# A change to a kernel

A Trainium2 kernel in raw Bass. Each change is traced through the code before it is run; then its result is given, and at the end why.

## The inputs

From the reference program:

~~~python
D_MODEL = 1024
BATCH = 1
SEQ = 2048
DEPTH = 2
CHUNK = 64
HEAD_DIM = 64
RMS_EPS = 1e-6
ATTN_SCALE = HEAD_DIM ** -0.5
A_HEADS = 4
A_V_DIM = 2 * HEAD_DIM
A_QK = A_HEADS * 2 * HEAD_DIM
A_WIDTH = A_HEADS * A_V_DIM
A_Q_BLOCK = 128
B_HEADS = 8
B_KV_HEADS = 2
B_GROUP = B_HEADS // B_KV_HEADS
B_WIDTH = B_HEADS * HEAD_DIM
B_KV = B_KV_HEADS * HEAD_DIM
WINDOW = 128
WINDOW_CHUNKS = WINDOW // CHUNK
T5_BUCKETS = 32
T5_MAX_DIST = 128
C_HEADS = 16
C_WIDTH = C_HEADS * HEAD_DIM
C_LEFT_CHUNKS = 8
C_BAND = (C_LEFT_CHUNKS + 1) * CHUNK
C_REL_CLIP = 128
EVEN_SIZES = (A_QK, A_QK, A_WIDTH, A_WIDTH, B_WIDTH, B_KV, B_KV, B_WIDTH)
EVEN_IN = 2 * A_QK + 2 * A_WIDTH + 2 * B_WIDTH + 2 * B_KV
EVEN_OUT = A_WIDTH + B_WIDTH
ODD_IN = 4 * C_WIDTH
N_EVEN = (DEPTH + 1) // 2
N_ODD = DEPTH // 2
kernel_name = 'chunk_causal_hybrid_diffattn_swa_chunkattn'
_drawn_inputs = setup_inputs
def setup_inputs(seed: int = 0) -> dict:
    key = jax.random.key(seed)
    ks = jax.random.split(key, 12)
    def nrm(k, shape, scale):
        return jax.random.normal(k, shape, jnp.float32) * scale
    return {
        'x': nrm(ks[0], (BATCH, SEQ, D_MODEL), 1.0),
        'norm_g': 1.0 + nrm(ks[1], (DEPTH, D_MODEL), 0.02),
        'final_g': 1.0 + nrm(ks[2], (D_MODEL,), 0.02),
        't5_table': nrm(ks[3], (T5_BUCKETS, A_HEADS + B_HEADS), 0.2),
        'w_in_even': nrm(ks[4], (N_EVEN, D_MODEL, EVEN_IN), D_MODEL ** -0.5),
        'w_out_even': nrm(ks[5], (N_EVEN, EVEN_OUT, D_MODEL), EVEN_OUT ** -0.5),
        'lam_params': nrm(ks[6], (N_EVEN, 4, HEAD_DIM), 0.1),
        'subln_g': 1.0 + nrm(ks[7], (N_EVEN, A_V_DIM), 0.02),
        'sinks': nrm(ks[8], (N_EVEN, B_HEADS), 0.5),
        'w_in_odd': nrm(ks[9], (N_ODD, D_MODEL, ODD_IN), D_MODEL ** -0.5),
        'w_out_odd': nrm(ks[10], (N_ODD, C_WIDTH, D_MODEL), C_WIDTH ** -0.5),
        'c_rel_bias': nrm(ks[11], (N_ODD, C_HEADS, 2 * C_REL_CLIP + 1), 0.2),
    }
def setup_inputs(seed=0):
    import zlib
    import numpy as np
    out = dict(_drawn_inputs(seed))
    spreads = {}
    factors = {'norm_g': 4.019, 'final_g': 7.758, 'subln_g': 8.0, 'sinks': 64.0, 'c_rel_bias': 7.612}
    for name, (base, spread) in spreads.items():
        noise = np.random.default_rng([zlib.crc32(name.encode()), seed]).standard_normal(out[name].shape)
        drawn = base * np.exp(spread * noise) if base else spread * noise
        out[name] = jnp.asarray(drawn.astype(out[name].dtype))
    for name, factor in factors.items():
        out[name] = (out[name] * factor).astype(out[name].dtype)
    return out
~~~

## The kernel

This version passes the check below. Parts that the changes do not touch are left out, as marked.

~~~python
from contextlib import ExitStack
import concourse.bass as bass
from concourse import mybir
F32 = mybir.dt.float32
F32R = mybir.dt.float32r
ALU = mybir.AluOpType
ACT = mybir.ActivationFunctionType
AX = mybir.AxisListType
P = 128
SEQ, D = 2048, 1024
KC = D // P
TILES = SEQ // P
BLK = 512
NBLK = SEQ // BLK
TPB = BLK // P
HD = 64
EPS = 1e-6
SCALE = HD ** -0.5
A_HEADS, B_HEADS, B_GROUP, C_HEADS = 4, 8, 4, 16
# ... lines 20 to 25 left out
REL = 383
# ... lines 27 to 51 left out
class Stage:
    def __init__(self, nc, ctx, name, before=None):
        self.nc, self.ctx, self.name, self.before = nc, ctx, name, before
# ... lines 55 to 58 left out
    def sb(self, name, shape, dt=F32):
        return self.ctx.enter_context(self.nc.sbuf_tensor(f"{self.name}_{name}", shape, dt))
    def ps(self, name, shape):
        return self.ctx.enter_context(self.nc.psum_tensor(f"{self.name}_{name}", shape, F32))
    def sem(self, name):
        self.semaphores.append(self.ctx.enter_context(self.nc.semaphore(f"{self.name}_{name}")))
# ... lines 65 to 67 left out
def project(nc, before, name, keep, x_dram, g_dram, w_dram, w_loaded, blocks, slabs, scr, held, ahead, src=None, ready=None):
    with ExitStack() as ctx:
        st = Stage(nc, ctx, name, before)
        norm = g_dram is not None
        HK, HT = KC // 2, BLK
# ... lines 73 to 129 left out
        QUADS = ((0, 0), (1, 1), (1, 0), (0, 1))
        def tile_of(b):
            q, side = divmod(b, 2)
            p, q = divmod(q, PAIRS)
# ... lines 134 to 197 left out
        def block_of(n):
            e, quad = divmod(n, 4)
            p, s = divmod(e, N)
            rows, cols = QUADS[quad]
            return blocks[2 * slabs[s] + cols], p * 2 * HT + rows * HT
# ... lines 203 to 220 left out
        block = ctx.enter_context(nc.Block())
# ... lines 222 to 327 left out
        def _(sp):
# ... lines 329 to 369 left out
            def spread_row(r):
                sp.wait_ge(rows_stored, 48)
                one = scr[("row_a", "row_b", "row_c")[r]][0:1, 0:1]
                heads = (A_HEADS, B_HEADS, C_HEADS)[r]
                rows = bass.AP(tensor=one.tensor, offset=one.offset, ap=[[REL, heads], [0, P], [1, REL]])
                sp.dma_start(scr[("skew_a", "skew_b", "skew_c")[r]][:, :, 0:REL], rows).then_inc(rows_spread, 16)
# ... lines 376 to 404 left out
            for e in range(G):
                p, s = divmod(e, N)
# ... lines 407 to 430 left out
        def _(act):
# ... lines 432 to 444 left out
            def high(q, o):
# ... lines 446 to 448 left out
                nc.scalar.activation(a_hi[o][:, :, tokens_of(q)], bank_of(q, o)[:, :, :], ACT.Copy).then_inc(cast, 1)
# ... lines 450 to 455 left out
            def cast_weights(e, k):
# ... lines 457 to 463 left out
                nc.scalar.activation(w_hi[:, k, :, :], w_source(e, k), ACT.Copy).then_inc(w_cast, 1)
            def leave(n):
# ... lines 466 to 473 left out
                if kind == "v":
                    act.wait_ge(v_turned, v_index[n] + 1)
                    nc.scalar.activation(hi_out[:, buf, :].bitcast(F32), turned[v_index[n] % 2][:, :, :].rearrange("p t c -> p (t c)"), ACT.Copy).then_inc(act_done, 1)
                    return
                act.wait_ge(taken, taken_at(n))
                if kind == "qk":
                    nc.scalar.activation(hi_out[:, buf, :], full_out[:, buf, :], ACT.Copy, scale=factor).then_inc(act_done, 1)
# ... lines 481 to 498 left out
            nc.scalar.activation(first_sum[:, :], acc[0][:, :], ACT.Copy).then_inc(copied, 1)
# ... lines 500 to 516 left out
            for e in range(1, G):
                p, s = divmod(e, N)
# ... lines 519 to 523 left out
                nc.scalar.activation(first_sum[:, :], acc[4 * e % 6][:, :], ACT.Copy).then_inc(copied, 1)
# ... lines 525 to 587 left out
        def _(dve):
# ... lines 589 to 685 left out
            def fill_row(row, tab, heads, part):
                runs = t5_runs()
                cut = (len(runs) + 1) // 2
                for start, length, b in (runs[:cut], runs[cut:])[part]:
                    last = nc.vector.tensor_copy(row[:, start:start + length], tab[:, b:b + 1].to_broadcast([heads, length]))
# ... lines 691 to 769 left out
            for e in range(1, G):
                p, s = divmod(e, N)
# ... lines 772 to 854 left out
        def _(pe):
# ... lines 856 to 909 left out
            def product(e, k):
                p, s = divmod(e, N)
# ... lines 912 to 976 left out
class FirstAhead:
    LOADED = 16 * 6
    SPARED = 16 * 12
    def __init__(self, nc, ctx, scr, low):
        self.scr, self.low = scr, low
        self.loaded = ctx.enter_context(nc.semaphore("first_ahead"))
    def load(self, eng, part, row, rows, slots):
        cols = slice(0, BLK)
        source = self.scr[part][row:row + 2 * HD, cols].rearrange("(m p) t -> p m t", p=HD)
        eng.dma_start(self.low[rows, slots, cols].bitcast(F32), source).then_inc(self.loaded, 16)
    def keys(self, eng):
        for part, rows in (("qh", slice(0, HD)), ("ql", slice(HD, P))):
            self.load(eng, part, A_W, rows, slice(0, 2))
# ... lines 990 to 995 left out
class BandAhead:
    COLS = 3 * NEAR
    LOADED = 16 * 4
    def __init__(self, nc, ctx, scr, whole):
        self.scr, self.whole = scr, whole
        self.loaded = ctx.enter_context(nc.semaphore("band_ahead"))
# ... lines 1002 to 1007 left out
def skewed(rows, first, heads):
    one = rows[first:first + 1, 0:1, P - 1:P]
    return bass.AP(tensor=one.tensor, offset=one.offset, ap=[[ROW - 1, P], [P * ROW, heads], [1, NEAR]])
def diff_attn(nc, before, keep, scr, ssq, share, after, ahead):
    with ExitStack() as ctx:
        st = Stage(nc, ctx, "a", before)
# ... lines 1014 to 1019 left out
        PART = 2 * BLK
# ... lines 1021 to 1027 left out
        out_t = st.sb("out_t", [P, 2, BLK])
# ... lines 1029 to 1037 left out
        turned = st.ps("turned", [P, 2, BLK])
        o_ps = [st.ps(f"o{i}", [P, P]) for i in range(2)]
# ... lines 1040 to 1044 left out
        stored = st.sems("stored", 2)
# ... lines 1046 to 1068 left out
        block = ctx.enter_context(nc.Block())
        def load_map(eng, h, m, n):
            cols = slice(n * BLK, (n + 1) * BLK)
# ... lines 1072 to 1079 left out
        def _(sp):
            def load(h):
                b = h % 2
                for n in range(NBLK):
                    cols = slice(n * BLK, (n + 1) * BLK)
# ... lines 1085 to 1092 left out
            for n in range(G // TPB):
                h, r = divmod(n, NBLK)
                sp.wait_ge(out_left, n + 1)
                sp.dma_start(scr["ot"][h * P:(h + 1) * P, r * BLK:(r + 1) * BLK], out_t[:, n % 2, :]).then_inc(stored[n % 2], 16)
# ... lines 1097 to 1102 left out
            for b in range(2):
                sp.wait_ge(stored[b], 16 * (G // TPB // 2))
# ... lines 1105 to 1119 left out
        def _(pe):
# ... lines 1121 to 1139 left out
            def by_halves(source, t, cols):
                for r in range(2):
                    rows = slice(r * HD, (r + 1) * HD)
                    last = nc.tensor.transpose(turned[:, r, t * HD:(t + 1) * HD], source[rows, cols], keep["ident"][rows, rows])
# ... lines 1144 to 1166 left out
            def pv(g, k):
# ... lines 1168 to 1176 left out
                for t in range(at, at + tiles):
                    last = nc.tensor.matmul(o_ps[g % 2][:, :], prob_t[:, g % 2, t * P:(t + 1) * P], v_sb[h % 2][:, t, :], start=t == 0, stop=t == i)
# ... lines 1179 to 1195 left out
        def _(dve):
# ... lines 1197 to 1228 left out
            def output(g):
# ... lines 1230 to 1233 left out
                nc.vector.tensor_scalar(out[:, g % SLOTS, :], o_ps[g % 2][:, :], inv_sum[:, g % 8, 0:1], None, ALU.mult).then_inc(out_done, 1)
# ... lines 1235 to 1248 left out
        def _(act):
# ... lines 1250 to 1255 left out
            def leave(g, k):
# ... lines 1257 to 1262 left out
                nc.scalar.activation(prob_t[:, g % 2, at * P:(at + tiles) * P].rearrange("p (t r q) -> p t r q", r=2, q=HD), turned[:, :, 0:tiles * HD].rearrange("p r (t q) -> p t r q", q=HD), ACT.Copy).then_inc(prob_t_done, 1)
            def out_leaves(n):
                act.wait_ge(out_turned, n + 1)
                if n >= 2:
                    act.wait_ge(stored[n % 2], 16 * (n // 2))
                nc.scalar.activation(out_t[:, n % 2, :].rearrange("p (t r q) -> p t r q", r=2, q=HD),
                                     turned[:, :, 0:TPB * HD].rearrange("p r (t q) -> p t r q", q=HD), ACT.Copy, scale=keep["sub_g"][:, 0:1]).then_inc(out_left, 1)
# ... lines 1270 to 1276 left out
            act.dma_start(v_sb[0][:, 0:TPB, :], scr["v0_a"][0:BLK, 0:P].rearrange("(t p) c -> p t c", p=P)).then_inc(head_loaded[0][0], 16)
# ... lines 1278 to 1294 left out
class SmallReady:
    def __init__(self, nc, ctx, keep, scr, share):
        self.nc, self.keep, self.scr, self.share = nc, keep, scr, share
        self.v_flat = ctx.enter_context(nc.sbuf_tensor("ready_v", [P, SEQ], F32))
        self.v_sb = self.v_flat[:, :].rearrange("p (h t d) -> p h t d", h=2, d=HD)
        self.bias = ctx.enter_context(nc.sbuf_tensor("ready_bias", [P, B_HEADS, NEAR], F32))
        self.loaded, self.keys_loaded, self.bias_loaded, self.masked = (
            ctx.enter_context(nc.semaphore(f"ready_{x}")) for x in ("loaded", "keys_loaded", "bias_loaded", "masked"))
# ... lines 1303 to 1317 left out
    def fill_bias(self, pool):
        nc, bias, masked = self.nc, self.bias, self.masked
        pool.dma_start(bias[:, :, 0:NEAR], skewed(self.scr["skew_b"], 0, B_HEADS)).then_inc(self.bias_loaded, 16)
        pool.wait_ge(self.bias_loaded, 16)
        nc.gpsimd.memset(bias[0:HD, :, NEAR - HD:NEAR], MASKED).then_inc(masked, 1)
        pool.wait_ge(masked, 1)
        nc.gpsimd.memset(bias[0:HD, :, 0:HD], MASKED).then_inc(masked, 1)
        pool.wait_ge(masked, 2)
        nc.gpsimd.memset(bias[HD:P, :, 0:P], MASKED).then_inc(masked, 1)
        pool.wait_ge(masked, 3)
class SecondReady:
    def __init__(self, nc, ctx, w_dram, w_loaded):
        self.x = ctx.enter_context(nc.sbuf_tensor("ready_x", [P, 2, D], F32, side="right"))
        self.w = ctx.enter_context(nc.sbuf_tensor("ready_w", [P, KC * SLAB], F32, side="right"))
        self.x_loaded = [ctx.enter_context(nc.semaphore(f"ready_x{i}")) for i in range(4)]
        self.w_v, self.w_loaded = w_dram.rearrange("(c p) n -> p c n", p=P), w_loaded
    def load_tiles(self, sp, tiles):
        for b, t in enumerate((TPB, 0)):
            sp.dma_start(self.x[:, b, :], tiles[t]).then_inc(self.x_loaded[b], 16)
    def load_weights(self, pool):
        pool.dma_start(self.w[:, :].rearrange("p (c n) -> p c n", c=KC), self.w_v[:, :, 0:SLAB]).then_inc(self.w_loaded, 16)
class OutputReady:
    def __init__(self, nc, ctx, name, scr, heads, blocks):
        def sb(what, shape):
            return ctx.enter_context(nc.sbuf_tensor(f"{name}_{what}", shape, F32, side="right"))
        self.nc, self.heads, self.earlier = nc, heads, KC - heads // 2
        self.o, self.g = ([blocks[2 * b + x].bitcast(F32).rearrange("p a (c t) -> p (a c) t", t=BLK) for b in range(2)] for x in (0, 1))
        self.wide = sb("wide", [P, 2, KC, P])
# ... lines 1346 to 1352 stand in the diff
            for buf, part in ((self.o[0], self.ot), (self.g[0], self.gt)):
                sp.dma_start(buf[:, :, i * P:(i + 1) * P], part[:, :, i * P:(i + 1) * P]).then_inc(self.tile_loaded[i], 16)
    def widen(self, t, rms):
        nc, n = self.nc, self.earlier
        if n:
            nc.gpsimd.tensor_copy(self.wide[:, t % 2, 0:n, :], rms[:, :, t:t + 1].to_broadcast([P, n, P])).then_inc(self.widened, 1)
        nc.gpsimd.tensor_copy(self.wide[:, t % 2, n:KC, :].rearrange("p c (h d) -> p (c h) d", d=HD),
                              self.inv_sums[:, :, t:t + 1].to_broadcast([P, self.heads, HD])).then_inc(self.widened, 1)
def band_attn(nc, before, name, keep, scr, heads, back, q_row, k_row, v_dram, skew, o_row, w_dram, w_loaded, w_hi, w_lo, post, share, ahead):
    with ExitStack() as ctx:
        st = Stage(nc, ctx, name, before)
        q_sb = [[share[4 * b + x] for x in range(2)] for b in range(2)]
        k_sb = [[share[4 * b + 2 + x] for x in range(2)] for b in range(2)]
        v_sb = st.sb("v", [P, 2, 2, TILES, HD])
        sums = post.sums
        WIDE = (back + 1) * P
        MAIN = 4
        bias = st.sb("bias", [P, 4, WIDE])
        prob = st.sb("prob", [P, 4, WIDE])
        prob_t = st.sb("prob_t", [P, 2, back + 1, 2, P])
        o_out = st.sb("o_out", [P, 2, BLK])
        neg_max = st.sb("neg_max", [P, 4])
        logits = [st.ps(f"logits{i}", [P, 2 * BLK]) for i in range(2)]
        END = BLK + NEAR
        turned = st.ps("turned", [P, 2, BLK])
        turned_far = st.ps("turned_far", [P, BLK])
        o_ps = st.ps("o", [P, BLK])
        HALVES = 2
# ... lines 1381 to 1387 left out
        qk_done, max_done, exp_done, pv_done, o_done = (
            st.sem(x) for x in ("qk_done", "max_done", "exp_done", "pv_done", "o_done"))
        pair_turned, far_begun, main_copied, far_copied = (st.sem(x) for x in ("pair_turned", "far_begun", "main_copied", "far_copied"))
        stored = post.stored
# ... lines 1392 to 1395 left out
        HP = heads // 2
        PAIRS = HP * TILES
        GROUP = 4
        STORES = TILES // GROUP
# ... lines 1400 to 1406 left out
        fars = [sum(width(e) > MAIN for e in range(s)) for s in range(PAIRS + 1)]
        block = ctx.enter_context(nc.Block())
        def values(hp, tiles):
            return v_dram[2 * hp:2 * hp + 2].rearrange("h p t d -> p h t d")[:, :, tiles, :]
        def first_piece(eng, n, x):
            cols = slice(*FIRST[n])
            part = scr[("qh", "ql")[x]]
            if FIRST[n][1] > ahead.COLS:
                eng.dma_start(q_sb[0][x][:, cols].bitcast(F32), part[q_row:q_row + P, cols]).then_inc(first_loaded[n], 16)
                eng.dma_start(k_sb[0][x][:, cols].bitcast(F32), part[k_row:k_row + P, cols]).then_inc(first_loaded[n], 16)
            if x == 0:
                tiles = slice(FIRST[n][0] // P, FIRST[n][1] // P)
                eng.dma_start(v_sb[:, 0, :, tiles, :], values(0, tiles)).then_inc(first_loaded[n], 16)
        def load_qk(eng, hp, n):
            b, cols, loaded = hp % 2, slice(n * HALF, (n + 1) * HALF), pair_loaded[hp % 2][n]
            for x, part in enumerate((scr["qh"], scr["ql"])):
                eng.dma_start(q_sb[b][x][:, cols].bitcast(F32), part[q_row + hp * P:q_row + (hp + 1) * P, cols]).then_inc(loaded, 16)
                eng.dma_start(k_sb[b][x][:, cols].bitcast(F32), part[k_row + hp * P:k_row + (hp + 1) * P, cols]).then_inc(loaded, 16)
        def load_v(eng, hp, n):
            tiles = slice(n * HALF // P, (n + 1) * HALF // P)
            eng.dma_start(v_sb[:, hp % 2, :, tiles, :], values(hp, tiles)).then_inc(v_loaded[hp % 2][n], 16)
        @block.sync
        def _(sp):
            for n in range(len(FIRST)):
                first_piece(sp, n, 0)
            for n in range(HALVES):
                load_qk(sp, 1, n)
                load_v(sp, 1, n)
            def store(hp, r):
# ... lines 1436 to 1442 stand in the diff
                    if r == 0 and 1 <= hp < HP - 1:
                        sp.wait_ge(qk_done, TILES * hp)
                        for n in range(HALVES):
                            load_qk(sp, hp + 1, n)
                        sp.wait_ge(pv_done, TILES * hp)
# ... lines 1448 to 1455 stand in the diff
        def _(pool):
            masks = [0]
            def mask(ins):
                masks[0] += 1
                ins.then_inc(bias_masked, 1)
                pool.wait_ge(bias_masked, masks[0])
            def load_bias(hp):
                if hp >= 2:
                    pool.wait_ge(max_done, 2 * TILES * (hp - 1))
                two = slice(2 * (hp % 2), 2 * (hp % 2) + 2)
                pool.dma_start(bias[:, two, WIDE - NEAR:WIDE], skewed(skew, 2 * hp, 2)).then_inc(bias_loaded[hp % 2], 16)
            def finish_bias(hp):
                pool.wait_ge(bias_loaded[hp % 2], 16 * (hp // 2 + 1))
                two = slice(2 * (hp % 2), 2 * (hp % 2) + 2)
                nc.gpsimd.memset(bias[0:HD, two, WIDE - HD:WIDE], MASKED).then_inc(bias_set, 1)
                pool.wait_ge(bias_set, hp + 1)
            load_bias(0)
            mask(nc.gpsimd.memset(bias[:, 0:2, 0:WIDE - NEAR], 0.0))
            mask(nc.gpsimd.memset(bias[HD:P, 0:2, 0:HD], MASKED))
            finish_bias(0)
            load_bias(1)
            mask(nc.gpsimd.memset(bias[:, 2:4, 0:WIDE - NEAR], 0.0))
            mask(nc.gpsimd.memset(bias[HD:P, 2:4, 0:HD], MASKED))
            finish_bias(1)
            st.clear_before(pool)
            pool.wait_ge(first_loaded[-1], 16 * (LOADS + 1))
            def weights(n):
                cols = slice(n * W_PART, (n + 1) * W_PART)
# ... lines 1484 to 1490 left out
            for n in range(D // W_PART):
                if 2 <= n < HP:
# ... lines 1493 to 1496 left out
            pool.wait_ge(post.inverted, 1)
            post.widen(0, None)
            post.widen(1, None)
        @block.tensor
        def _(pe):
            def qk(s):
                hp, i = divmod(s, TILES)
# ... lines 1504 to 1513 left out
                cuts = [(END - w * P, BLK, i - w + 1)] if w > 2 else []
                near = min(w, 2)
                cuts.append((END - near * P, END, i - near + 1))
                for lo, hi, tile in cuts:
                    for n, (x, y) in enumerate(((0, 0), (0, 1), (1, 0))):
                        for half in range(2):
                            rows = slice(half * HD, (half + 1) * HD)
                            last = nc.tensor.matmul(logits[half][:, lo:hi], q_sb[b][x][rows, i * P:(i + 1) * P],
                                                    k_sb[b][y][rows, tile * P:tile * P + hi - lo], start=n == 0, stop=n == 2)
                last.then_inc(qk_done, 1)
            def transposes(s):
# ... lines 1525 to 1532 left out
                for n in range(len(upper)):
# ... lines 1534 to 1537 left out
                    for part, (a, t) in enumerate((upper[n], lower[n])):
                        rows = slice(part * HD, (part + 1) * HD)
                        to = turned[:, part, (2 * t + a) * HD:(2 * t + a + 1) * HD] if t < MAIN else turned_far[:, (2 * part + a) * HD:(2 * part + a + 1) * HD]
                        last = nc.tensor.transpose(to, prob[rows, (2 * s + a) % 4, t * P:(t + 1) * P], keep["ident"][rows, rows])
# ... lines 1542 to 1544 left out
            def pv(s):
                hp, i = divmod(s, TILES)
# ... lines 1547 to 1549 left out
                if s % GROUP == 0 and s >= GROUP:
                    pe.wait_ge(o_done, s // GROUP)
# ... lines 1552 to 1559 left out
                for t in range(w):
                    for half in range(2):
                        v = v_sb[:, hp % 2, half, i - w + 1 + t, :]
                        last = nc.tensor.matmul(o_ps[half * HD:(half + 1) * HD, at:at + P], v,
# ... lines 1564 to 1573 left out
        def _(dve):
            def maximum(s, half):
                hp, i = divmod(s, TILES)
# ... lines 1577 to 1581 left out
                dve.wait_ge(qk_done, s + 1)
                b = 2 * (hp % 2) + half
                nc.vector.tensor_tensor_reduce(out=prob[:, j, 0:n], in0=logits[half][:, END - n:END], in1=bias[:, b, WIDE - n:WIDE],
                                               scale=1.0, scalar=HIGHEST, op0=ALU.add, op1=ALU.min, accum_out=neg_max[:, j:j + 1]).then_inc(max_done, 1)
            def main_leaves(s):
                dve.wait_ge(pair_turned, s + 1)
                if s >= 2:
                    dve.wait_ge(pv_done, s - 1)
                n = full(s)
                nc.vector.tensor_copy(prob_t[:, s % 2, 0:n, :, :].rearrange("p t a (r q) -> p r (t a) q", r=2),
                                      turned[:, :, 0:n * P].rearrange("p r (x q) -> p r x q", q=HD)).then_inc(main_copied, 1)
            for s in range(PAIRS + 1):
                if s < PAIRS:
                    maximum(s, 0)
                    maximum(s, 1)
                if s >= 1:
                    main_leaves(s - 1)
            dve.wait_ge(exp_done, 2 * PAIRS)
            nc.vector.reciprocal(post.inv_sums[:, :, :], sums[:, :, :]).then_inc(post.inverted, 1)
        @block.scalar
        def _(act):
            def exponential(s, half):
                hp, i = divmod(s, TILES)
                j = (2 * s + half) % 4
                act.wait_ge(max_done, 2 * s + half + 1)
                p = prob[:, j, 0:width(s) * P]
                nc.scalar.activation(p, p, ACT.Exp, bias=neg_max[:, j:j + 1], scale=-1.0,
                                     accum_out=sums[:, 2 * hp + half, i:i + 1]).then_inc(exp_done, 1)
# ... lines 1610 to 1616 stand in the diff
                if s >= 2:
                    act.wait_ge(pv_done, s - 1)
                nc.scalar.copy(prob_t[:, s % 2, MAIN, :, :].rearrange("p a (r q) -> p r a q", r=2),
                               turned_far[:, 0:2 * P].rearrange("p (r a q) -> p r a q", r=2, a=2)).then_inc(far_copied, 1)
            for n in range(len(FIRST)):
                first_piece(act, n, 1)
            for s in range(PAIRS + 2):
                if 1 <= s <= PAIRS and width(s - 1) > MAIN:
                    far_leaves(s - 1)
                if s < PAIRS:
                    exponential(s, 0)
                    exponential(s, 1)
                if s >= 2 and (s - 2) % GROUP == GROUP - 1:
                    output_leaves((s - 2) // GROUP)
        return st
def small_attn(nc, before, keep, scr, w_dram, w_loaded, w_hi, w_lo, post, share, ready, ssq, rms):
    with ExitStack() as ctx:
        st = Stage(nc, ctx, "b", before)
        q_sb = [[share[4 * b + x] for x in range(2)] for b in range(2)]
        k_sb = [[share[4 * b + 2 + x] for x in range(2)] for b in range(2)]
        v_sb, bias, sums = ready.v_sb, ready.bias, post.sums
# ... lines 1638 to 1644 stand in the diff
        W_PART = P
        w_raw = st.sb("w_raw", [P, KC, W_PART])
        logits = [[st.ps(f"logits{b}{half}", [P, BLK]) for half in range(2)] for b in range(2)]
        turned = st.ps("turned", [P, 2, BLK])
        o_ps = st.ps("o", [P, 2, BLK])
        HALVES = 2
        HALF = SEQ // HALVES
        pair_loaded = [st.sems(f"pair_loaded{b}_", HALVES) for b in range(2)]
        qk_done, max_done, exp_done, turned_done, copied, pv_done, o_done = (
            st.sem(x) for x in ("qk_done", "max_done", "exp_done", "turned_done", "copied", "pv_done", "o_done"))
        sink_less, sink_done, summed = (st.sem(x) for x in ("sink_less", "sink_done", "summed"))
        mean_done, root_done, rms_done = (st.sem(x) for x in ("mean_done", "root_done", "rms_done"))
        w_hi_done, w_lo_done = (st.sem(x) for x in ("w_hi_done", "w_lo_done"))
        stored = post.stored
        w_v = w_dram.rearrange("(c p) n -> p c n", p=P)
        HP = B_HEADS // 2
        PER = TILES // TWO
        N = HP * PER
        STORES = TILES // TPB
        LOADS = 2
        def k_set(hp):
            return 2 * hp // B_GROUP
        def width(i):
            return min(i, 1) + 1
        def tiles_of(n):
            return [(j, n % PER * TWO + j) for j in range(TWO)]
        def copies_of(n):
            return [(0, 2), (4, 8)] if n % PER == 0 else [(0, 8)]
        copies = [sum(len(copies_of(m)) for m in range(n)) for n in range(N + 1)]
        block = ctx.enter_context(nc.Block())
        def load_q(eng, hp, n):
            b, cols = hp % 2, slice(n * HALF, (n + 1) * HALF)
            for x, part in enumerate((scr["qh"], scr["ql"])):
                row = 2 * A_W + hp * P
                eng.dma_start(q_sb[b][x][:, cols].bitcast(F32), part[row:row + P, cols]).then_inc(pair_loaded[b][n], 16)
        @block.sync
        def _(sp):
            ready.load_more(sp)
            for hp in range(HP):
                for r in range(STORES):
# ... lines 1685 to 1698 stand in the diff
        def _(pool):
            st.clear_before(pool)
            def weights(n):
                cols = slice(n * W_PART, (n + 1) * W_PART)
                if n >= 1:
                    pool.wait_ge(w_lo_done, n)
                pool.dma_start(w_raw[:, :, :], w_v[:, :, cols]).then_inc(w_loaded, 16)
                pool.wait_ge(w_loaded, 16 + 16 * n)
                nc.gpsimd.tensor_copy(w_hi[:, :, cols], w_raw[:, :, :]).then_inc(w_hi_done, 1)
                pool.wait_ge(w_hi_done, 1 + n)
                nc.gpsimd.tensor_tensor(w_lo[:, :, cols], w_raw[:, :, :], w_hi[:, :, cols].bitcast(F32), ALU.subtract).then_inc(w_lo_done, 1)
            for n in range(D // W_PART):
                weights(n)
            pool.wait_ge(w_lo_done, D // W_PART)
            pool.wait_ge(post.inverted, 1)
            post.widen(0, rms)
            post.widen(1, rms)
        @block.tensor
        def _(pe):
            def qk(n):
                hp = n // PER
                b, kb = hp % 2, k_set(hp)
                if n == 0:
                    pe.wait_ge(ready.loaded, ready.LOADED)
                if hp >= 2 and n % PER % (PER // HALVES) == 0:
                    pe.wait_ge(pair_loaded[b][n % PER // (PER // HALVES)], 16 * LOADS * (hp // 2))
                if n == 2 * PER:
                    pe.wait_ge(ready.keys_loaded, ready.KEYS_LOADED)
                if n >= 2:
                    pe.wait_ge(max_done, 2 * TWO * (n - 1))
                for j, i in tiles_of(n):
                    w = width(i)
                    to = slice(j * NEAR + (2 - w) * P, (j + 1) * NEAR)
                    for step, (x, y) in enumerate(((0, 0), (0, 1), (1, 0))):
                        for half in range(2):
                            rows = slice(half * HD, (half + 1) * HD)
                            last = nc.tensor.matmul(logits[n % 2][half][:, to], q_sb[b][x][rows, i * P:(i + 1) * P],
                                                    k_sb[kb][y][rows, (i - w + 1) * P:(i + 1) * P], start=step == 0, stop=step == 2)
                last.then_inc(qk_done, 1)
            def transposes(n):
                if n >= 1:
                    pe.wait_ge(copied, copies[n])
                for j, i in tiles_of(n):
                    for a in range(2):
                        pe.wait_ge(exp_done, 2 * TWO * n + 2 * j + a + 1)
                        for t in range(width(i)):
                            at = (4 * j + 2 * t + a) * HD
                            for part in range(2):
                                rows = slice(part * HD, (part + 1) * HD)
                                last = nc.tensor.transpose(turned[:, part, at:at + HD], prob[rows, n % 2, j, a, t * P:(t + 1) * P], keep["ident"][rows, rows])
                last.then_inc(turned_done, 1)
            def pv(n):
                hp = n // PER
                pe.wait_ge(copied, copies[n + 1])
                if n % 2 == 0 and n >= 4:
                    pe.wait_ge(o_done, n // 2 - 1)
                for j, i in tiles_of(n):
                    w = width(i)
                    at = (n % 2 * TWO + j) * P
                    for t in range(w):
                        for half in range(2):
                            last = nc.tensor.matmul(o_ps[half * HD:(half + 1) * HD, n // 2 % 2, at:at + P], v_sb[:, k_set(hp), i - w + 1 + t, :],
# ... lines 1761 to 1770 left out
        def _(dve):
# ... lines 1772 to 1791 left out
                    dve.wait_ge(pv_done, n - 1)
                for lo, hi in copies_of(n):
                    nc.vector.tensor_copy(prob_t[:, n % 2, lo:hi, :].rearrange("p x (r q) -> p r x q", r=2),
                                          turned[:, :, lo * HD:hi * HD].rearrange("p r (x q) -> p r x q", q=HD)).then_inc(copied, 1)
            for n in range(N + 1):
                if n < N:
                    maxima(n)
                if n == N:
                    dve.wait_ge(max_done, 2 * TWO * N)
                    nc.vector.tensor_tensor(sink_exp[:, :, :], neg_max[:, :, :], keep["sink"][:, :].unsqueeze(2).to_broadcast([P, B_HEADS, TILES]), ALU.subtract).then_inc(sink_less, 1)
                if n >= 1:
                    leaves(n - 1)
            dve.wait_ge(root_done, 1)
            link(nc.vector.reciprocal(rms[:, :, :], root[:, :, :]))
            sharpen(nc, link, rms[:, :, :], mean[:, :, :], root[:, :, :])
            dve.wait_ge(exp_done, 2 * TWO * N)
            dve.wait_ge(sink_done, 1)
            nc.vector.tensor_tensor(sums[:, :, :], sums[:, :, :], sink_exp[:, :, :], ALU.add).then_inc(summed, 1)
            dve.wait_ge(summed, 1)
            nc.vector.reciprocal(post.inv_sums[:, :, :], sums[:, :, :]).then_inc(post.inverted, 1)
        @block.scalar
        def _(act):
            def exponentials(n):
                hp = n // PER
                for j, i in tiles_of(n):
                    for half in range(2):
                        h = 2 * hp + half
                        act.wait_ge(max_done, 2 * TWO * n + 2 * j + half + 1)
                        p = prob[:, n % 2, j, half, 0:width(i) * P]
# ... lines 1821 to 1829 stand in the diff
                if n == N:
                    act.wait_ge(sink_less, 1)
                    nc.scalar.activation(sink_exp[:, :, :], sink_exp[:, :, :], ACT.Exp).then_inc(sink_done, 1)
                    act.wait_ge(mean_done, 1)
                    nc.scalar.activation(root[:, :, :], mean[:, :, :], ACT.Sqrt).then_inc(root_done, 1)
                if n >= 2 and n % 2 == 1:
                    output_leaves(n // 2 - 1)
        return st
def output(nc, before, name, keep, scr, x_dram, w_hi, w_lo, y_dram, norm_dram, gain_dram, post, rms=None, after=None):
    with ExitStack() as ctx:
        st = Stage(nc, ctx, name, before)
        o_sb, g_sb = post.o, post.g
        m_hi = st.sb("m_hi", [P, 2, KC, P], F32R)
        m_lo = st.sb("m_lo", [P, 2, KC, P], F32R)
        gated, mix = st.sb("gated", [P, KC, P]), st.sb("mix", [P, KC, P])
        x_sb = st.sb("x", [P, 2, D])
        y_sb = st.sb("y", [P, 2, D])
        n_sb = st.sb("n", [P, 2, D])
        gain = st.sb("gain", [P, D])
        ssq, mean, root, inv = (st.sb(x, [P, TILES]) for x in ("ssq", "mean", "root", "inv"))
        acc = [st.ps(f"acc{i}", [P, BLK]) for i in range(4)]
        junk = st.ps("junk", [P, D])
        spread = st.ps("spread", [P, 2, KC * HD])
        spread_tokens = spread[:, :, :].rearrange("p r (c t) -> p c r t", t=HD)
        spread_done, scaled = (st.sem(x) for x in ("spread_done", "scaled"))
        gain_loaded = st.sem("gain_loaded")
        blk_loaded, x_loaded, y_stored, n_stored = (st.sems(x, 2) for x in ("blk_loaded", "x_loaded", "y_stored", "n_stored"))
        mixed, hi_done, lo_done, mm_done, y_done = (st.sem(x) for x in ("mixed", "hi_done", "lo_done", "mm_done", "y_done"))
        sq_done, mean_done, root_done, inv_done, normed = (st.sem(x) for x in ("sq_done", "mean_done", "root_done", "inv_done", "normed"))
        ot = scr["ot"].rearrange("(c p) t -> p c t", p=P)
        gt = scr["gt"].rearrange("(c p) t -> p c t", p=P)
        x_v, y_v, n_v = (None if d is None else d.rearrange("(t p) d -> t p d", p=P) for d in (x_dram, y_dram, norm_dram))
        block = ctx.enter_context(nc.Block())
        @block.gpsimd
        def _(pool):
            st.clear_before(pool)
            if after is not None:
                after.load_weights(pool)
            for t in range(2, TILES):
                pool.wait_ge(spread_done, t - 1)
                post.widen(t, rms)
        @block.sync
        def _(sp):
            def load_block(b):
# ... lines 1874 to 1880 stand in the diff
                if t >= 2:
                    sp.wait_ge(y_done, 2 * (t - 1))
                sp.dma_start(x_sb[:, t % 2, :], x_v[t]).then_inc(x_loaded[t % 2], 16)
            load_x(0)
            load_x(1)
            sp.dma_start(gain[:, :], gain_dram.partition_broadcast(P)).then_inc(gain_loaded, 16)
            for t in range(TILES):
                if t + 2 < TILES:
                    load_x(t + 2)
                if t == 0:
                    load_block(1)
                elif t % TPB == 0 and t // TPB + 1 < NBLK:
                    load_block(t // TPB + 1)
                if y_v is not None:
                    sp.wait_ge(y_done, 2 * (t + 1))
                    sp.dma_start(y_v[t], y_sb[:, t % 2, :]).then_inc(y_stored[t % 2], 16)
                sp.wait_ge(normed, t + 1)
                sp.dma_start(n_v[t], n_sb[:, t % 2, :]).then_inc(n_stored[t % 2], 16)
                if after is not None and t == TPB + 2:
                    sp.wait_ge(n_stored[0], 16 * (TPB // 2 + 1))
                    after.load_tiles(sp, n_v)
            for s in n_stored + (y_stored if y_v is not None else []):
                sp.wait_ge(s, 16 * TILES // 2)
        @block.scalar
        def _(act):
            def hi(t):
                act.wait_ge(mixed, t + 1)
                if t >= 2:
                    act.wait_ge(mm_done, 2 * (t - 1))
                nc.scalar.activation(m_hi[:, t % 2, :, :], mix[:, :, :], ACT.Copy).then_inc(hi_done, 1)
# ... lines 1911 to 1921 left out
        def _(dve):
# ... lines 1923 to 1927 left out
            def split(t):
                b = t // TPB
                if b == 0:
                    dve.wait_ge(post.tile_loaded[t], 32)
# ... lines 1932 to 1943 left out
            for t in range(TILES):
# ... lines 1945 to 1951 left out
                for half in range(2):
                    u = 2 * t + half
                    dve.wait_ge(mm_done, u + 1)
                    cols = slice(half * BLK, (half + 1) * BLK)
# ... lines 1956 to 1964 left out
        def _(pe):
            def spreads(t):
                if t >= 1:
                    pe.wait_ge(scaled, t)
                pe.wait_ge(post.widened, (t + 1) * (2 if post.earlier else 1))
                for c in range(KC):
                    for r in range(2):
                        rows = slice(r * HD, (r + 1) * HD)
                        last = nc.tensor.transpose(spread[:, r, c * HD:(c + 1) * HD], post.wide[rows, t % 2, c, :], keep["ident"][rows, rows])
                last.then_inc(spread_done, 1)
            spreads(0)
            for t in range(TILES):
# ... lines 1977 to 1979 left out
                for half in range(2):
# ... lines 1981 to 1984 left out
                    for c in range(KC):
                        for mt, wt in ((m_hi, w_hi), (m_lo, w_hi), (m_hi, w_lo)):
                            last = nc.tensor.matmul(acc[u % 4][:, :], mt[:, t % 2, c, :], wt[:, c, half * BLK:(half + 1) * BLK],
# ... lines 1988 to 1997 left out
def trunk(nc, src, out):
    scr = {name: nc.dram_tensor(f"scr_{name}", shape, dt, kind="Internal").ap() for name, shape, dt in (
        ("qh", (2 * C_W, SEQ), F32), ("ql", (2 * C_W, SEQ), F32), ("gt", (D, SEQ), F32), ("ot", (D, SEQ), F32),
# ... lines 2001 to 2003 left out
    with ExitStack() as ctx:
        keep = {name: ctx.enter_context(nc.sbuf_tensor(f"keep_{name}", shape, F32)) for name, shape in (
            ("ident", [P, P]), ("sink", [P, B_HEADS]), ("sub_g", [P, 1]), ("nlam", [P, 1]))}
        w_loaded = [ctx.enter_context(nc.semaphore(f"w_loaded{i}")) for i in range(6)]
        x, norm_g = src["x"][0], src["norm_g"]
        def out_weights(where, name):
            return [where.enter_context(nc.sbuf_tensor(f"{name}_{part}", [P, KC, D], F32R, side="right")) for part in ("hi", "lo")]
# ... lines 2011 to 2016 left out
        ssq, rms = (ctx.enter_context(nc.sbuf_tensor(name, [P, A_HEADS, TILES], F32)) for name in ("ssq_a", "rms_a"))
        with ExitStack() as later:
            with ExitStack() as both:
                low = both.enter_context(nc.sbuf_tensor("share0_low", [P, 6, SEQ], F32R))
# ... lines 2021 to 2024 left out
                with ExitStack() as near:
# ... lines 2026 to 2030 left out
                    high = mid.enter_context(nc.sbuf_tensor("share0_high", [P, 2, SEQ], F32R, side="right"))
                    share += [high[:, x, :] for x in range(2)]
                    post = OutputReady(nc, mid, "post0", scr, B_HEADS, [low[:, 2 * x:2 * x + 2, :] for x in range(3)] + [high[:, :, :]])
                    stage = small_attn(nc, stage, keep, scr, src["w_out_even"][0], w_loaded[1], w_hi, w_lo, post, share, small, ssq, rms)
                with mid:
                    stage = output(nc, stage, "o0", keep, scr, x, w_hi, w_lo, scr["x1"], scr["xn"], norm_g[1], post, rms, second)
            whole = ctx.enter_context(nc.sbuf_tensor("share1", [P, 8, SEQ], F32R))
# ... lines 2038 to 2040 left out
        with ExitStack() as mid:
            w_hi, w_lo = out_weights(mid, "w_out1")
            post = OutputReady(nc, mid, "post1", scr, C_HEADS, [whole[:, 2 * x:2 * x + 2, :] for x in range(4)])
            stage = band_attn(nc, stage, "c", keep, scr, C_HEADS, 4, 0, C_W, scr["v1"], scr["skew_c"], 0,
                              src["w_out_odd"][0], w_loaded[3], w_hi, w_lo, post, [whole[:, x, :] for x in range(8)], band_ahead)
            stage = output(nc, stage, "o1", keep, scr, scr["x1"], w_hi, w_lo, None, out, src["final_g"], post)
# ... lines 2047 to 2059 left out
~~~

## The check

Each version is built for the chip and then run in the instruction-level simulator with its race detector on. The run must end, and the outputs must be finite and agree with the reference within bounds. A version can fail by a data race, a semaphore race, a deadlock, NaN or inf, wrong values, a read of memory that it has not written, or a refusal by the build. The simulator fills memory that was never written with NaN and refuses most reads of bytes that still belong to an earlier tile.

## Change 1, to the kernel above

~~~diff
--- before.py
+++ after.py
@@ -1346,7 +1346,7 @@
         self.sums, self.inv_sums = sb("sums", [P, heads, TILES]), sb("inv_sums", [P, heads, TILES])
         self.inverted, self.widened = (ctx.enter_context(nc.semaphore(f"{name}_{x}")) for x in ("inverted", "widened"))
         self.tile_loaded = [ctx.enter_context(nc.semaphore(f"{name}_tile_loaded{i}")) for i in range(TPB)]
-        self.stored = [ctx.enter_context(nc.semaphore(f"{name}_stored{i}")) for i in range(2)]
+        self.stored = [ctx.enter_context(nc.semaphore(f"{name}_stored{i}")) for i in range(TILES // TPB)]
         self.ot, self.gt = (scr[x].rearrange("(c p) t -> p c t", p=P) for x in ("ot", "gt"))
     def load(self, sp):
         for i in range(TPB):
@@ -1436,7 +1436,7 @@
                 n = STORES * hp + r
                 sp.wait_ge(o_done, n + 1)
                 rows = slice(o_row + hp * P, o_row + (hp + 1) * P)
-                sp.dma_start(scr["ot"][rows, r * BLK:(r + 1) * BLK], o_out[:, n % 2, :]).then_inc(stored[n % 2], 16)
+                sp.dma_start(scr["ot"][rows, r * BLK:(r + 1) * BLK], o_out[:, n % 2, :]).then_inc(stored[r], 16)
             for hp in range(HP):
                 for r in range(STORES):
                     store(hp, r)
@@ -1448,8 +1448,7 @@
                         for n in range(HALVES):
                             load_v(sp, hp + 1, n)
                     if r == 0 and hp == HP - 1:
-                        sp.wait_ge(stored[0], 16 * (STORES // 2 * hp + 1))
-                        sp.wait_ge(stored[1], 16 * (STORES // 2 * hp))
+                        sp.wait_ge(stored[0], 16 * HP)
                         sp.wait_ge(qk_done, TILES * hp)
                         post.load(sp)
         @block.gpsimd
@@ -1610,7 +1609,7 @@
             def output_leaves(n):
                 act.wait_ge(pv_done, (n + 1) * GROUP)
                 if n >= 2:
-                    act.wait_ge(stored[n % 2], 16 * (n // 2))
+                    act.wait_ge(stored[(n - 2) % STORES], 16 * ((n - 2) // STORES + 1))
                 nc.scalar.activation(o_out[:, n % 2, :], o_ps[:, :], ACT.Copy).then_inc(o_done, 1)
             def far_leaves(s):
                 act.wait_ge(pair_turned, s + 1)
@@ -1638,7 +1637,7 @@
         TWO = 2
         prob = st.sb("prob", [P, 2, TWO, 2, NEAR])
         prob_t = st.sb("prob_t", [P, 2, 4 * TWO, P])
-        o_out = st.sb("o_out", [P, 2, BLK])
+        o_out = st.sb("o_out", [P, TILES // TPB, BLK])
         neg_max = st.sb("neg_max", [P, B_HEADS, TILES])
         sink_exp = st.sb("sink_exp", [P, B_HEADS, TILES])
         mean, root = st.sb("mean", [P, A_HEADS, TILES]), st.sb("root", [P, A_HEADS, TILES])
@@ -1685,14 +1684,13 @@
                     n = STORES * hp + r
                     sp.wait_ge(o_done, n + 1)
                     rows = slice(A_W + hp * P, A_W + (hp + 1) * P)
-                    sp.dma_start(scr["ot"][rows, r * BLK:(r + 1) * BLK], o_out[:, n % 2, :]).then_inc(stored[n % 2], 16)
+                    sp.dma_start(scr["ot"][rows, r * BLK:(r + 1) * BLK], o_out[:, r, :]).then_inc(stored[r], 16)
                     if r == 0 and 1 <= hp < HP - 1:
                         sp.wait_ge(qk_done, PER * hp)
                         for half in range(HALVES):
                             load_q(sp, hp + 1, half)
                     if r == 0 and hp == HP - 1:
-                        sp.wait_ge(stored[0], 16 * (STORES // 2 * hp + 1))
-                        sp.wait_ge(stored[1], 16 * (STORES // 2 * hp))
+                        sp.wait_ge(stored[0], 16 * HP)
                         sp.wait_ge(qk_done, PER * hp)
                         post.load(sp)
         @block.gpsimd
@@ -1821,9 +1819,10 @@
                         nc.scalar.activation(p, p, ACT.Exp, bias=neg_max[:, h, i:i + 1], scale=-1.0, accum_out=sums[:, h, i:i + 1]).then_inc(exp_done, 1)
             def output_leaves(g):
                 act.wait_ge(pv_done, 2 * (g + 1))
-                if g >= 2:
-                    act.wait_ge(stored[g % 2], 16 * (g // 2))
-                nc.scalar.activation(o_out[:, g % 2, :], o_ps[:, g % 2, :], ACT.Copy).then_inc(o_done, 1)
+                hp, r = divmod(g, STORES)
+                if hp >= 1:
+                    act.wait_ge(stored[r], 16 * hp)
+                nc.scalar.activation(o_out[:, r, :], o_ps[:, g % 2, :], ACT.Copy).then_inc(o_done, 1)
             for n in range(N + 2):
                 if n < N:
                     exponentials(n)
@@ -1874,7 +1873,7 @@
                 if b >= 2:
                     sp.wait_ge(mixed, TPB * (b - 1))
                     sp.wait_ge(lo_done, TPB * (b - 1))
-                    sp.wait_ge(post.stored[1], 16 * post.heads)
+                sp.wait_ge(post.stored[b], 16 * (post.heads // 2))
                 for buf, part in ((o_sb, ot), (g_sb, gt)):
                     sp.dma_start(buf[b % 2][:, :, :], part[:, :, b * BLK:(b + 1) * BLK]).then_inc(blk_loaded[b % 2], 16)
             def load_x(t):
~~~

### Trace

1. The diff, in order.
 - `OutputReady.stored`: 2 semaphores become `TILES // TPB` = 16 // 4 = 4.
 - `band_attn` `store`: increments `stored[r]` instead of `stored[n % 2]`; `o_out` keeps 2 slots.
 - `band_attn` sync, last pair: two waits become `stored[0] >= 16 * HP`.
 - `band_attn` `output_leaves`: the reuse wait is rewritten.
 - `small_attn` `o_out`: 2 slots become 4.
 - `small_attn` store: reads slot `r`, increments `stored[r]`; the wait before `post.load` is replaced as above.
 - `small_attn` `output_leaves`: writes slot `r`, waits `stored[r]` from `hp` 1 on.
 - `output` `load_block`: the wait on `post.stored[1]`, made only for b >= 2, becomes `post.stored[b]` for every b.

2. Names and indices. Both attention stages bind `stored = post.stored`, and `STORES` is 4 in each (16 // 4), so r in 0..3 fits 4 semaphores. `load_block` is called with b = 1 at t = 0, then b = 2 at t = 4 and b = 3 at t = 8; at t = 12 the test `t // TPB + 1 < NBLK` fails. No index leaves the list. `diff_attn` has its own `st.sems("stored", 2)`, which is untouched.

3. Does the band reuse wait name the right store? Slot n % 2 was last read by store n-2. That store has r = (n-2) % 4 and is number (n-2)//4 + 1 on its semaphore. At n = 2: `stored[0] >= 16`, store 0. At n = 5: `stored[3] >= 16`, store 3. At n = 6: `stored[0] >= 32`, store 4. At n = 31: `stored[1] >= 128`, store 29, which has r = 1 and is the eighth there. Each count needs every earlier increment on that semaphore as well, so it cannot be met without the right one.

4. Can two band stores in flight share one semaphore? The Trainium skill's DMA page warns that two DMAs sharing a semaphore can meet a count together. Store n+4 is issued after `o_done >= n+5`, which comes from `output_leaves(n+4)`. ScalarE runs in strict queue order, and its earlier `output_leaves(n+2)` waited for store n. Store n has therefore landed before store n+4 starts.

5. The wait before `post.load` in the band stage. At hp = 7, r = 0, store 28 has just been issued, and `stored[0] >= 128` asks for eight r = 0 stores: n = 0, 4, ..., 28. `post.load` reads columns `i * P` to `(i + 1) * P`, i = 0..3, so 0 to 511 of `ot`, precisely the r = 0 columns of all rows. The dropped `stored[1]` wait covered odd n, columns 512 to 1023 and 1536 to 2047, which this load does not touch. The load's targets are `o[0]` and `g[0]`, share 0 to 3, last read by the matmuls of hp = 6; `qk_done >= 112` stays and covers hp 0..6. Nothing lost here.

6. Small stage, slot reuse. HP = 4, N = 4 * 8 = 32, so g runs 0..15. g = 0..3 (hp 0) write slots 0..3 for the first time without a wait. g = 4: slot 0, `stored[0] >= 16`, store 0. g = 9: hp 2, r 1, `stored[1] >= 32`, stores 1 and 5. g = 15: `stored[3] >= 48`, stores 3, 7, 11. The store reads slot r after `o_done >= n + 1`, so writer and reader agree on the slot. Increments on one semaphore are ordered too: store g+4 needs `output_leaves(g+4)`, which waited for store g.

7. PSUM in the small stage. The read is still `o_ps[:, g % 2, :]`, filled at `n // 2 % 2`, and PE's `o_done >= n // 2 - 1` for n >= 4 is unchanged. At n = 4 it wants one copy, g = 0, which frees bank half 0. The source slot and destination slot now differ in number, but each has its own guard.

8. Could SP and ScalarE block each other? At n = 12 SP waits `stored[0] >= 64`; the four r = 0 stores are all issued, the last just above. It then waits `qk_done >= 24`. PE reaching that needs pairs before g = 12, whose reuse waits name stores up to g = 7, all issued earlier. `output_leaves(13)` waits for store 9, also issued. The middle branch at hp = 1 and 2 waits `qk_done` 8 and 16 as before, with stores older than it already queued. In the band, `output_leaves(30)` needs store 28 and `output_leaves(31)` needs store 29, whose issue needs only `o_done >= 30`. No cycle.

9. Is the wider buffer leaving a DRAM read unguarded? In the two-slot form, writing g = 15 had to await store 13; with four slots it awaits store 11. After the small stage, stores 13, 14 and 15 may be unfinished. `load_block(1)` reads columns 512 to 1023, written by r = 1 including store 13. It now waits `post.stored[1] >= 16 * (8 // 2)` = 64, all four r = 1 stores. `load_block(2)` and `(3)` wait `stored[2]` and `stored[3]` at 64, covering 14 and 15. For the band, 16 * 8 = 128 is eight stores per r. The old single `stored[1]` wait is gone, but each block now awaits its own columns. The suspicion closes on `sp.wait_ge(post.stored[b], 16 * (post.heads // 2))`.

10. Do those waits block? All are met by DMAs issued in the preceding stage, from the same engine; none depends on the output stage.

11. Bytes of `o_out` after the small stage ends. It grows from 4 KiB to 8 KiB per partition. Stores 13 to 15 may still read slots 1 to 3 when the next stage reuses SBUF. Only if `near` holds exactly `ready_v` and `ready_bias` do the sizes place them under `y_sb`: 16 KiB ready, 16 KiB `prob` and `prob_t`, against 16 KiB `m_hi`/`m_lo`, 8 KiB `gated`/`mix`, 8 KiB `x`. On that placement slot 1 lies in the second half of `y_sb[:, 0]`, first written at t = 0, and slots 2 and 3 in `y_sb[:, 1]`, first written at t = 1. Those writes follow a whole tile of matmuls. No printed wait orders them; the stage-boundary lines and the first allocations are left out, so this stays an open risk.

12. Space. The `small_attn` tensors plus the ready buffers come to roughly 46 KiB with the growth: 16 + 8 + 8 + 8 + 2 + 4. The following `output` stage, beside the same `low`, `high`, weights and post buffers, needs 16 + 8 + 24 + 4 = 52 KiB. A fit there leaves room here, unless unseen lines hold more in `near`.

13. Two extra semaphores per post object fit only if the total allows; the total cannot be formed. Operand legality is unaffected: ScalarE copies fp32 PSUM to SBUF with 512 columns, as the shape `o_out[:, r, :]` gives.

14. Weighing. Every reuse and every DRAM read of `ot` has an exact count. The riskiest new access is `load_block(1)` after store 13, closed by its new wait on `stored[1]`. The residual doubts are the reuse of `o_out`'s bytes across the stage boundary and unseen resource totals. The forecast is that the version passes.

Verdict before the run: it passes the check (chance of passing: 87 in 100).

### Result

The version passed the check. It also gave the right result on a Trainium2 chip.

## Why change 1 passed

A near version failed with a semaphore race:

~~~text
SemaphoreRace: Activation (I-13913) waits for semaphore $188 post0_stored0 >= 16, which can be met by SP (I-11994) (incremented it to 16) and also by SP (I-11998) (incremented it to 32): on hardware the wait may pass after either.
~~~

From that version to this one (the hunks that bear on the fault; 5 others are left out):

~~~diff
--- before.py
+++ after.py
@@ -1347,5 +1347,5 @@
         self.inverted, self.widened = (ctx.enter_context(nc.semaphore(f"{name}_{x}")) for x in ("inverted", "widened"))
         self.tile_loaded = [ctx.enter_context(nc.semaphore(f"{name}_tile_loaded{i}")) for i in range(TPB)]
-        self.stored = [ctx.enter_context(nc.semaphore(f"{name}_stored{i}")) for i in range(2)]
+        self.stored = [ctx.enter_context(nc.semaphore(f"{name}_stored{i}")) for i in range(TILES // TPB)]
         self.ot, self.gt = (scr[x].rearrange("(c p) t -> p c t", p=P) for x in ("ot", "gt"))
     def load(self, sp):
@@ -1639,6 +1638,5 @@
         prob = st.sb("prob", [P, 2, TWO, 2, NEAR])
         prob_t = st.sb("prob_t", [P, 2, 4 * TWO, P])
-        OUTS = 4
-        o_out = st.sb("o_out", [P, OUTS, BLK])
+        o_out = st.sb("o_out", [P, TILES // TPB, BLK])
         neg_max = st.sb("neg_max", [P, B_HEADS, TILES])
         sink_exp = st.sb("sink_exp", [P, B_HEADS, TILES])
@@ -1687,5 +1685,5 @@
                     sp.wait_ge(o_done, n + 1)
                     rows = slice(A_W + hp * P, A_W + (hp + 1) * P)
-                    sp.dma_start(scr["ot"][rows, r * BLK:(r + 1) * BLK], o_out[:, n % OUTS, :]).then_inc(stored[n % 2], 16)
+                    sp.dma_start(scr["ot"][rows, r * BLK:(r + 1) * BLK], o_out[:, r, :]).then_inc(stored[r], 16)
                     if r == 0 and 1 <= hp < HP - 1:
                         sp.wait_ge(qk_done, PER * hp)
@@ -1823,7 +1820,8 @@
             def output_leaves(g):
                 act.wait_ge(pv_done, 2 * (g + 1))
-                if g >= OUTS:
-                    act.wait_ge(stored[g % 2], 16 * ((g - OUTS) // 2 + 1))
-                nc.scalar.activation(o_out[:, g % OUTS, :], o_ps[:, g % 2, :], ACT.Copy).then_inc(o_done, 1)
+                hp, r = divmod(g, STORES)
+                if hp >= 1:
+                    act.wait_ge(stored[r], 16 * hp)
+                nc.scalar.activation(o_out[:, r, :], o_ps[:, g % 2, :], ACT.Copy).then_inc(o_done, 1)
             for n in range(N + 2):
                 if n < N:
~~~

The place most easily broken is reuse of the four `o_out` slots in `small_attn`. The first four copies need no free slot, so four stores can be in flight at once. Two things keep them apart: each store increments its own `stored[r]`, and slot r is rewritten only after `act.wait_ge(stored[r], 16 * hp)`. Store g+4 cannot be issued before copy g+4, and that copy has waited for store g. So at most one store is in flight per semaphore, and each threshold can be met in one way only.

The near version also had four slots, but two semaphores: `then_inc(stored[n % 2], 16)`. Stores 0 and 2 both raised `stored[0]` with no wait for store 0 between them. At g = 4 the wait is `16 * ((g - OUTS) // 2 + 1)` = 16, which either could satisfy. This matches the message: `post0_stored0 >= 16`, met at 16 or at 32. I-11994 and I-11998 are likely stores 0 and 2, and I-13913 likely the copy for g = 4.

The message gives the rule. The Trainium skill's DMA page adds that increments of two DMAs sharing a semaphore can mix.

The original kernel also used `stored[n % 2]`, but with two slots: copy g waited for store g-2, which kept one store in flight per semaphore.

The trace in hindsight. The forecast was right. Step 6 decided it: "store g+4 needs `output_leaves(g+4)`, which waited for store g"; step 4 makes the same argument for the band stage, whose two slots wait for store n-2. Recounted, the thresholds hold: 16, 32 and 48 at g = 4, 9 and 15, and 128 at n = 31. One clause of step 8 is too narrow: the issue of store 29 does not need "only `o_done >= 30`", since SP runs in order and first passes the waits on `stored[0]` and `qk_done` before `post.load(sp)`. Those are met by store 28 and by earlier matmuls, so its finding of no cycle stands.

Step 14 ranks the read of `ot` as riskiest, while the near run shows that semaphore sharing was the sharper risk; step 6 had closed it.

Steps 11, 12 and 13 rest on left-out lines. The build settles space and semaphore count. In step 11 the detector reported no race for the real placement; the printed lines still do not show what orders those bytes, and one right chip run does not prove an order.

To carry over. When a store buffer gets more slots, check, for each wait on a completion semaphore, that every store increment it does not count is ordered after the wait or after the increments it counts: for instance, give each slot its own semaphore, or show that the later store is issued only after a wait for the earlier one.
